# A change to a kernel

A Trainium2 kernel in Tile. Each change is traced through the code before it is run; then its result is given, and at the end why.

## The inputs

From the reference program:

~~~python
D_MODEL = 1024
BATCH = 1
SEQ = 1024
DEPTH = 1
HEAD_DIM = 64
D_MIX = D_MODEL
GDN_HEADS = (D_MIX // 2) // HEAD_DIM
GDN_WIDTH = GDN_HEADS * HEAD_DIM
SWA_Q_HEADS = (D_MIX - GDN_WIDTH) // HEAD_DIM
SWA_KV_HEADS = 2
SWA_GROUP = SWA_Q_HEADS // SWA_KV_HEADS
SWA_WIDTH = SWA_Q_HEADS * HEAD_DIM
SWA_KV_WIDTH = SWA_KV_HEADS * HEAD_DIM
WINDOW = 128
CONV_WIDTH = 4
CHUNK = 64
D_FF = ((8 * D_MODEL // 3 + 255) // 256) * 256
PROJ_WIDTH = 4 * GDN_WIDTH + 2 * GDN_HEADS + SWA_WIDTH + 2 * SWA_KV_WIDTH
EPS = 1e-6
kernel_name = 'hymba_gdn_swa_adaln'
_drawn_inputs = setup_inputs
def setup_inputs(seed: int = 0) -> dict:
    key = jax.random.key(seed)
    ks = jax.random.split(key, 20)
    f32 = jnp.float32
    nrm = lambda k, shape, scale: jax.random.normal(k, shape, f32) * scale
    gain = lambda k, shape: 1.0 + 0.1 * jax.random.normal(k, shape, f32)
    a_init = jax.random.uniform(ks[6], (DEPTH, GDN_HEADS), f32, 1.0, 16.0)
    dt = jnp.exp(jax.random.uniform(ks[7], (DEPTH, GDN_HEADS), f32, np.log(1e-3), np.log(1e-1)))
    return {
        'x': nrm(ks[0], (BATCH, SEQ, D_MODEL), 1.0),
        'c': nrm(ks[1], (BATCH, D_MODEL), 1.0),
        'w_ada': nrm(ks[2], (DEPTH, D_MODEL, 6 * D_MODEL), D_MODEL ** -0.5),
        'b_ada': nrm(ks[3], (DEPTH, 6 * D_MODEL), 0.1),
        'norm1_w': gain(ks[4], (DEPTH, D_MODEL)),
        'w_in': nrm(ks[5], (DEPTH, D_MODEL, PROJ_WIDTH), D_MODEL ** -0.5),
        'conv_w': nrm(ks[8], (DEPTH, CONV_WIDTH, 1, 3 * GDN_WIDTH), CONV_WIDTH ** -0.5),
        'a_log': jnp.log(a_init),
        'dt_bias': dt + jnp.log(-jnp.expm1(-dt)),
        'gdn_norm_w': gain(ks[9], (DEPTH, HEAD_DIM)),
        'q_norm_w': gain(ks[10], (DEPTH, HEAD_DIM)),
        'k_norm_w': gain(ks[11], (DEPTH, HEAD_DIM)),
        'sinks': nrm(ks[12], (DEPTH, SWA_Q_HEADS), 1.0),
        'w_out': nrm(ks[13], (DEPTH, D_MIX, D_MODEL), D_MIX ** -0.5),
        'norm2_w': gain(ks[14], (DEPTH, D_MODEL)),
        'w_gate': nrm(ks[15], (DEPTH, D_MODEL, D_FF), D_MODEL ** -0.5),
        'w_up': nrm(ks[16], (DEPTH, D_MODEL, D_FF), D_MODEL ** -0.5),
        'w_down': nrm(ks[17], (DEPTH, D_FF, D_MODEL), D_FF ** -0.5),
    }
def setup_inputs(seed=0):
    import zlib
    import numpy as np
    out = dict(_drawn_inputs(seed))
    spreads = {}
    factors = {'q_norm_w': 5.361, 'k_norm_w': 5.981, 'sinks': 26.984}
    for name, (base, spread) in spreads.items():
        noise = np.random.default_rng([zlib.crc32(name.encode()), seed]).standard_normal(out[name].shape)
        drawn = base * np.exp(spread * noise) if base else spread * noise
        out[name] = __import__('jax').numpy.asarray(drawn.astype(out[name].dtype))
    for name, factor in factors.items():
        out[name] = (out[name] * factor).astype(out[name].dtype)
    return out
~~~

## The kernel

This version passes the check below. Parts that the changes do not touch are left out, as marked.

~~~python
from contextlib import ExitStack
import concourse.bass as bass
import concourse.tile as tile
from concourse import mybir
from concourse.masks import make_identity
from concourse._compat import with_exitstack
F32 = mybir.dt.float32
F32R = mybir.dt.float32r
BF16 = mybir.dt.bfloat16
I32 = mybir.dt.int32
AF = mybir.ActivationFunctionType
ALU = mybir.AluOpType
AX = mybir.AxisListType
PSUM = bass.MemoryType.PSUM
P = 128
T = 1024
TH = 512
D = 1024
KT = D // P
H = 8
HD = 64
NB = T // P
FF = 2816
FF_CHUNKS = (6, 6, 6, 4)
ADA_TAGS = "bcd" * 5 + "bcde" * 4 + "d"
ADA_ITER = 14
ADA_DVE = ()
VISITS_A = (6, 4, 4, 4, 8, 12, 8, 4, 4, 6, 2, 10, 8, 2, 4, 2, 8, 10)
VISITS_B = (2, 4, 8, 7, 15, 16, 2, 14, 4)
WARM = (36, 16, 24, 8, 0)
START_FILL = 6
START_DVE = (0, 1, 2, 7)
LOADS = ((), (2,), (3,), (), (4,), (), (), (5,))
JOIN = (0, 0, 1, 2, 3)
POOL_AT = (("w2",), ("m3", "w3"), ("m4",), ("m5", "m6", "k0", "k1"), ("k2", "k3"), (), (), ())
POOL_AT = tuple(tuple((s[0], int(s[1])) for s in a) for a in POOL_AT)
PRELUDE = ((0, 'm'), (6, 'm'), (6, 'q2'), (2, 'm'))
GATE_HOOKS = 16
Q3_HOOKS = (0, 5)
GATE_FILL = 5
SWA_FROM = 10
SWA_HOOKS = 36
SWA_PIECES = 80
OUT_FROM = 29
EPS = 1e-6
NEG = -1.0e30
SMALL = 123
NSK = 272
@with_exitstack
def tile_hybrid_layer(
    ctx: ExitStack,
    tc: tile.TileContext,
    xT: bass.AP,
    small: bass.AP,
    rowvec: bass.AP,
    ada: bass.AP,
    ada2: bass.AP,
    wmain: bass.AP,
    wskv: bass.AP,
    wout: bass.AP,
    wgate: bass.AP,
    wup: bass.AP,
    wdown: bass.AP,
    yT: bass.AP,
):
    nc = tc.nc
    pe, dve, act, pool, sp = nc.tensor, nc.vector, nc.scalar, nc.gpsimd, nc.sync
    cp = ctx.enter_context(tc.tile_pool(name="cp", bufs=1))
    px = ctx.enter_context(tc.tile_pool(name="px", bufs=6))
    stacks = {"left": [], "right": []}
    def open_pool(name, bufs, side="left"):
        stacks[side].append(tc.alloc_tile_pool(name=name, bufs=bufs, side=side, reuse_waits="tile"))
        return stacks[side][-1]
    def close_pools(n, side="left"):
        for _ in range(n):
            stacks[side].pop().release()
    p16 = open_pool("p16", 4)
    p8 = open_pool("p8", 4)
    wp = open_pool("wp", 2)
    p4 = open_pool("p4", 2, "right")
    psp = ctx.enter_context(tc.tile_pool(name="psp", bufs=1, space=PSUM))
    P_BUFS = {"u": 2, "sw": 2, "q0": 1, "q1": 1, "qq": 2}
    def t4(name, shape=(P, T), tag=None, dt=F32):
        if tag is None:
            return px.tile(list(shape), dt, tag="s4", name=name)
        return (px if tag == "e" else p4).tile(list(shape), dt, tag="s4" + tag, name=name, bufs=2)
    def t2(name):
        return cp.tile([P, TH], F32, tag="scr", name=name, bufs=3)
    def bank(tag, name):
        return psp.tile([P, TH], F32, tag=tag, name=name, bufs=P_BUFS[tag])
    cnt = {"warm": 0, "sm": 0, "dense": 0, "all": 0}
    def sm(name, q=None):
        if q is None:
            q = cnt["sm"] % 4
            cnt["sm"] += 1
        return bank(("q0", "q1", "qq", "qq")[q], name)
    def dbank(name, tags=("u", "sw"), key="dense"):
        t = tags[cnt[key] % len(tags)]
        cnt[key] += 1
        return bank(t, name)
    def r(ap):
        return ap.bitcast(F32R)
    def bc(ap, shape):
        return ap.broadcast_to(list(shape))
    def half(hf):
        return slice(hf * TH, hf * TH + TH)
    ctx.enter_context(tc.manual_schedule(engines={mybir.EngineType.PE}))
    ident = cp.tile([P, P], F32, name="ident")
    make_identity(nc, ident)
    ones1 = cp.tile([P, 1], F32, name="ones1")
    pool.memset(ones1, 1.0)
    onesbd = cp.tile([P, P], F32, name="onesbd")
# ... lines 113 to 115 left out
    tribd = cp.tile([P, P], F32, name="tribd")
    pool.affine_select(out=tribd, in_=onesbd, compare_op=ALU.is_ge, fill=0.0, base=0,
                       pattern=[[1, P]], channel_multiplier=-1)
    cmask = cp.tile([P, HD], F32, name="cmask")
# ... lines 120 to 124 left out
    def load_x(hf):
        for k in range(KT):
            if k % 2 == 0:
                xt[k // 2, hf] = t4(f"xt{k}_{hf}", (P, 2, TH), tag="abad"[2 * hf + k // 4])
            done["x"] = sp.dma_start(out=xt[k // 2, hf][:, k % 2], in_=xT[k, :, half(hf)])
    def xs(k, hf):
        return xt[k // 2, hf][:, k % 2]
    sml = cp.tile([P, SMALL], F32, name="sml")
    sp.dma_start(out=sml, in_=small)
    load_x(0)
    rv = cp.tile([P, 24], F32, name="rv")
# ... lines 136 to 148 left out
    def rsqrt(out, x, n, name):
        tmp = cp.tile([P, 3, 32], F32, tag="rsq", name=f"rsq_{name}", bufs=2)
        y, t, hx = (tmp[:, i, 0:n] for i in range(3))
        dve.tensor_scalar(out=y.bitcast(I32), in0=x.bitcast(I32), scalar1=-0.5, scalar2=1597463007.0,
                          op0=ALU.mult, op1=ALU.add)
        dve.tensor_scalar(out=hx, in0=x, scalar1=-0.5, scalar2=None, op0=ALU.mult)
        for i in range(3):
            dve.tensor_tensor(out=t, in0=y, in1=y, op=ALU.mult)
            dve.tensor_tensor(out=t, in0=t, in1=hx, op=ALU.mult)
            last = dve.scalar_tensor_tensor(out=(out if i == 2 else y), in0=t, scalar=1.5, in1=y,
                                            op0=ALU.add, op1=ALU.mult)
        return last
    def split(hi, lo, src, eng):
        act.activation(out=r(hi), in_=src, func=AF.Copy)
        last = eng.tensor_tensor(out=r(lo), in0=src, in1=hi, op=ALU.subtract)
        if eng is pool:
            done["pool"] = last
    def wunit(src, name, kt=KT, eng=None, parts=None, raw=None, steps=1):
        if parts is None:
            w = wp.tile([P, 2, KT, P], F32, tag="w", name=name)
            parts = w[:, 0], w[:, 1]
        if raw is None:
            raw = wp.tile([P, KT, P], F32, tag="wr", name=name + "r")
        sp.dma_start(out=raw[:, 0:kt], in_=src)
        for i in range(steps):
            ks_ = slice(i * kt // steps, (i + 1) * kt // steps)
            split(parts[0][:, ks_], parts[1][:, ks_], raw[:, ks_], eng or pool)
        return parts
    def mm3(out, lhs, rhs, first, last):
        pe.matmul(out, lhsT=r(lhs[0]), rhs=r(rhs[0]), start=first, stop=False)
        pe.matmul(out, lhsT=r(lhs[0]), rhs=r(rhs[1]), start=False, stop=False)
        pe.matmul(out, lhsT=r(lhs[1]), rhs=r(rhs[0]), start=False, stop=last)
    def wpart(w, k):
        return w[0][:, k], w[1][:, k]
    def unit(ps, w, rhs, nk=KT):
        for k in range(nk):
            mm3(ps, wpart(w, k), rhs(k), k == 0, k == nk - 1)
            if k < nk - 1:
                yield
    def run(gen):
        for _ in gen:
            pass
    modc = cp.tile([P, 48], F32, name="modc")
    a1 = cp.tile([P, KT], F32, name="a1")
    a2 = cp.tile([P, KT], F32, name="a2")
# ... lines 194 to 199 left out
    def copy_cb():
        for g in range(2):
            act.activation(out=cb[:, half(g)], in_=ps_c[g], func=AF.Copy)
    def load_ada(u, tag=None):
        adat[u] = t4(f"ada{u}", tag=tag)
        done["ada"] = sp.dma_start(out=adat[u], in_=ada[u])
    def mod_col(u, eng=dve, bias=True):
        w = adat.pop(u)
        if eng is dve:
            dve.tensor_tensor_reduce(out=w, in0=w, in1=cb, scale=1.0, scalar=0.0, op0=ALU.mult, op1=ALU.add,
                                     accum_out=modc[:, u:u + 1])
        else:
            eng.tensor_tensor(out=w, in0=w, in1=cb, op=ALU.mult)
            act.activation(out=w, in_=w, func=AF.Copy, accum_out=modc[:, u:u + 1])
        if bias:
            dve.tensor_tensor(out=modc[:, u:u + 1], in0=modc[:, u:u + 1], in1=b_ada[:, u:u + 1], op=ALU.add)
    sel = cp.tile([P, 1], F32, name="sel")
# ... lines 217 to 219 left out
    ada_next = [16]
    def ada_load(tag):
        u = ada_next[0]
        ada_next[0] += 1
        adat[u] = t4(f"ada{u}", (P, KT, P), tag=tag)
        with tc.issue_after((done["kd"] if "kd" in done else done["x"]).ins):
            sp.dma_start(out=adat[u], in_=ada2[u - 16])
    def ada_gen(u0, q=None):
        ps = sm(f"ps_ada{u0}", q)
        for m in range(2):
            for n in (2 * m, 2 * m + 1):
                w = adat.pop(u0 + n)
                for k in range(KT):
                    g = k % 4
                    pe.matmul(ps[32 * g:32 * g + 32, n * P:(n + 1) * P], lhsT=bc(c_col[:, k:k + 1], (P, 32)), rhs=w[:, k],
                              start=k < 4, stop=k >= 4, tile_position=(0, 32 * g))
            yield
        row = t2(f"ada_row{u0}")
        act.activation(out=row, in_=ps, func=AF.Copy)
        yield
        for n in range(4):
            pe.matmul(ps[:, n:n + 1], lhsT=row[:, n * P:(n + 1) * P], rhs=sel, start=True, stop=True)
        dve.tensor_tensor(out=modc[:, u0:u0 + 4], in0=ps[:, 0:4], in1=b_ada[:, u0:u0 + 4], op=ALU.add)
        yield
    def rstd(ps, name):
        ms = cp.tile([P, 4], F32, tag="ms", name=f"ms_{name}", bufs=2)
        dve.tensor_scalar(out=ms, in0=ps[:, 0:4], scalar1=1.0 / D, scalar2=EPS, op0=ALU.mult, op1=ALU.add)
        rs = cp.tile([P, 4], F32, tag="rs", name=f"rs_{name}", bufs=2)
        rstd_done[name] = rsqrt(rs, ms, 4, name)
        return rs
    def rstd_row(rs, name, q=None):
        pr = sm(f"rowps_{name}", q)
        for i in range(4):
            pe.transpose(out=pr[:, i * P:(i + 1) * P], in_=bc(rs[:, i:i + 1], (P, P)), identity=ident)
        row = t2(f"row_{name}")
        done["row"] = act.activation(out=row, in_=pr, func=AF.Copy)
        return row
    rows, rstd_done = {}, {}
    ht = [p16.tile([P, 2, 2, T], F32, tag="s16", name=f"h{k}") for k in range(4)]
    def h_hl(hf):
        return lambda k: (ht[k // 2][:, k % 2, 0, half(hf)], ht[k // 2][:, k % 2, 1, half(hf)])
    def keep_warm(n):
        ps = sm(f"warm{cnt['warm']}", 3)
        cnt["warm"] += 1
        for _ in range(n):
            pe.transpose(out=ps[:, 0:P], in_=ident, identity=ident)
# ... lines 266 to 285 left out
    def modulate(hi, lo, out, x, row, a, sh, eng):
        if eng is dve:
            done["dve"] = dve.scalar_tensor_tensor(out=out, in0=x, scalar=a, in1=row, op0=ALU.mult, op1=ALU.mult)
            act.activation(out=r(hi), in_=out, func=AF.Identity, bias=sh)
            done["lo"] = dve.scalar_tensor_tensor(out=r(lo), in0=out, scalar=sh, in1=hi, op0=ALU.add, op1=ALU.subtract)
        else:
            done["pool"] = eng.tensor_tensor(out=out, in0=x, in1=row, op=ALU.mult)
            act.activation(out=r(hi), in_=out, func=AF.Identity, scale=a, bias=sh)
            act.activation(out=out, in_=out, func=AF.Identity, scale=a, bias=sh)
            done["lo"] = dve.tensor_tensor(out=r(lo), in0=out, in1=hi, op=ALU.subtract)
    def modulate1(k, hf, row):
        hi, lo = h_hl(hf)(k)
        modulate(hi, lo, xs(k, hf), xs(k, hf), row, a1[:, k:k + 1], modc[:, k:k + 1], dve if (k % 2 == 0 if hf else k in (0, 1, 2, 7)) else pool)
    ktok, vs, abt = None, None, cp.tile([P, NB, 16], F32, name="abt")
    def skv_mm(ps, i, k):
        hi, lo = h_hl(i // 4)(k)
        tk = slice((i % 4) * P, (i % 4) * P + P)
        mm3(ps[:, 0:NSK], (hi[:, tk], lo[:, tk]), (wk_hi[:, k], wk_lo[:, k]), k == 0, k == KT - 1)
    def skv_out(ps, i):
        act.activation(out=abt[:, i], in_=ps[:, 256:272], func=AF.Copy)
        act.activation(out=ktok[:, i], in_=ps[:, 0:128], func=AF.Copy)
        act.activation(out=vs[:, i], in_=ps[:, 128:256], func=AF.Copy)
    tails = cp.tile([P, 12, 3], F32, name="tails")
    kns, kq, vts = {}, {}, {}
    def conv(ps, out, ct, hf):
        w = convw[:, ct * 4:ct * 4 + 4]
        act.activation(out=out, in_=ps, func=AF.Copy, scale=w[:, 3:4])
        for d in (1, 2, 3):
            dve.scalar_tensor_tensor(out=out[:, d:], in0=ps[:, 0:TH - d], scalar=w[:, 3 - d:4 - d], in1=out[:, d:],
                                     op0=ALU.mult, op1=ALU.add)
        if hf == 0:
            dve.tensor_copy(out=tails[:, ct], in_=ps[:, TH - 3:TH])
        else:
            for d in (1, 2, 3):
                dve.scalar_tensor_tensor(out=out[:, 0:d], in0=tails[:, ct, 3 - d:3], scalar=w[:, 3 - d:4 - d],
                                         in1=out[:, 0:d], op0=ALU.mult, op1=ALU.add)
    def key_evac(p, hf, ps):
        if hf == 0:
            kns[p] = t4(f"kn{p}")
        out = kns[p][:, half(hf)]
        conv(ps, out, 4 + p, hf)
        act.activation(out=out, in_=out, func=AF.Silu)
    def query_evac(p, hf, ps):
        if hf == 0:
            kq[p] = p8.tile([P, NB, 256], F32, tag="s8", name=f"kq{p}")
        qt = t2(f"qt{p}_{hf}")
        conv(ps, qt, p, hf)
        act.activation(out=kq[p][:, 4 * hf:4 * hf + 4, 64:192], in_=qt.rearrange("p (b c) -> p b c", b=4), func=AF.Silu)
    def value_evac(p, hf, ps):
        if hf == 0:
            vts[p] = t4(f"v{p}")
        out = vts[p][:, half(hf)]
        conv(ps, out, 8 + p, hf)
        act.activation(out=out, in_=out, func=AF.Silu)
    ZD = tc.dram_tile([4, P, T], F32, name="ZD")
    def gate_evac(p, hf, ps):
        z = t2(f"z{p}_{hf}")
        act.activation(out=z, in_=ps, func=AF.Silu)
        sp.dma_start(out=ZD[p, :, half(hf)], in_=z)
    qss = {}
    def wquery_evac(p, hf, ps):
        if hf == 0:
            qss[p] = t4(f"qs{p}", tag="c")
        act.activation(out=qss[p][:, half(hf)], in_=ps, func=AF.Copy)
    BASE = {"gk": 0, "gq": 4, "gv": 8, "gz": 12, "sq": 16}
    EVAC = {"gk": key_evac, "gq": query_evac, "gv": value_evac, "gz": gate_evac, "sq": wquery_evac}
    def two_units(kinds, tags):
        w = [wunit(wmain[BASE[kind] + p], f"w_{kind}{p}") for kind, p in kinds]
        for hf in range(2):
            for i, (kind, p) in enumerate(kinds):
                yield from proj(kind, p, (hf,), w[i], tags)
    def proj(kind, p, halves=(0, 1), w=None, tags=("u", "sw")):
        if w is None:
            w = wunit(wmain[BASE[kind] + p], f"w_{kind}{p}_{halves[0]}")
        for hf in halves:
            ps = dbank(f"ps_{kind}{p}_{hf}", tags)
            yield from unit(ps, w, h_hl(hf))
            EVAC[kind](p, hf, ps)
            yield
    ATAG = ("ee", "cc", "dd", "ee", "cc", "dd", "ee", "cc")
    START = (("gk", 0), ("gk", 1), ("gq", 0), ("gq", 1))
    queue = {}
    def o(eng, fn, **kw):
        with ExitStack() as es:
            if eng in queue:
                es.enter_context(tc.issue_after(queue[eng].ins))
            queue[eng] = getattr(eng, fn)(**kw)
        return queue[eng]
    def load_pair(k):
        for u, tag in zip((k, k + 8), ATAG[k]):
            load_ada(u, tag)
    def start_col(u):
        w = adat.pop(u)
        o(dve, "tensor_tensor_reduce", out=w, in0=w, in1=cb, scale=1.0, scalar=0.0, op0=ALU.mult, op1=ALU.add,
          accum_out=modc[:, u:u + 1])
    def start_split(hi, lo, src):
        o(act, "activation", out=r(hi), in_=src, func=AF.Copy)
        done["pool"] = o(pool, "tensor_tensor", out=r(lo), in0=src, in1=hi, op=ALU.subtract)
    def halves(w):
        return (w[:, 0:4], w[:, 4:8])
    pre1 = cp.tile([P, KT], F32, name="pre1")
    o(dve, "scalar_tensor_tensor", out=pre1, in0=b_ada[:, 8:16], scalar=1.0, in1=n1w, op0=ALU.add, op1=ALU.mult)
    wg, w_raw = {}, {}
    for u in (0, 1):
        w = wp.tile([P, 2, KT, P], F32, tag="w", name=f"w_s{u}")
        wg[u] = w[:, 0], w[:, 1]
        w_raw[u] = wp.tile([P, KT, P], F32, tag="wr", name=f"w_s{u}r")
    w = p8.tile([P, 2, KT, P], F32, tag="s8", name="w_s2")
    wg[2] = w[:, 0], w[:, 1]
    wk_raw = p8.tile([P, KT, NSK], F32, tag="s8", name="wk_raw")
    wk_lo = p8.tile([P, KT, NSK], F32, tag="s8", name="wk_lo")
    wk_hi = p8.tile([P, KT, NSK], F32, tag="s8", name="wk_hi")
# ... lines 398 to 416 left out
    def load_w(u):
        if u == 4:
            sp.dma_start(out=wk_raw, in_=wskv)
        elif u == 5:
            with tc.issue_after(done["ada"].ins):
                load_x(1)
        else:
            sp.dma_start(out=w_raw[u], in_=wsrc[u])
# ... lines 425 to 445 left out
    def start_mm(u, k):
        if u < 4:
            mm3(ps_u[u], wpart(wg[u], k), h_hl(0)(k), k == 0, k == KT - 1)
        else:
            for i in range(3):
                skv_mm(ps_s[i], i, k)
# ... lines 452 to 467 left out
    def start_lo(k):
        hi, lo = h_hl(0)(k)
        x = xs(k, 0)
        if k in START_DVE:
            o(dve, "scalar_tensor_tensor", out=r(lo), in0=x, scalar=modc[:, k:k + 1], in1=hi, op0=ALU.add, op1=ALU.subtract)
        else:
            o(dve, "tensor_tensor", out=r(lo), in0=x, in1=hi, op=ALU.subtract)
    have = []
    for k in range(KT + 1):
        if k < KT:
# ... lines 478 to 482 left out
            for step in POOL_AT[k]:
                if step[0] == "w":
                    start_split(wg[step[1]][0], wg[step[1]][1], w_raw[step[1]])
                elif step[0] == "m":
                    o(pool, "tensor_tensor", out=xs(step[1], 0), in0=xs(step[1], 0), in1=rows[0], op=ALU.mult)
                else:
                    ks_ = slice(2 * step[1], 2 * step[1] + 2)
                    start_split(wk_hi[:, ks_], wk_lo[:, ks_], wk_raw[:, ks_])
        else:
            start_lo(k - 1)
            n1 = norm1_gen(1, 3)
            next(n1)
            ktok = t4("ktok", (P, NB, P))
            vs = t4("vs", (P, NB, P))
# ... lines 497 to 505 left out
        if k == KT - 1:
            for u in LOADS[7]:
                load_w(u)
    next(n1)
    with tc.issue_after(done["x"].ins):
        w_2 = [wunit(wmain[2], "w_gk2", parts=[t4(f"w_gk2{x}", (P, KT, P), tag="e") for x in "hl"]), wunit(wmain[6], "w_gq2")]
    def skv_unit(i):
        ps = dbank(f"ps_skv{i}")
        for k in range(KT):
            skv_mm(ps, i, k)
            if k < KT - 1:
                yield
        skv_out(ps, i)
        yield
# ... lines 520 to 522 left out
    for _ in range(START_FILL):
        next(first)
    next(n1)
    for k in range(KT):
        modulate1(k, 1, rows[1])
# ... lines 528 to 530 left out
    for i in range(3):
        skv_out(ps_s[i], i)
    def chain(*gens):
        for g in gens:
            yield from g
    def tok(name):
        return cp.tile([P, H, NB], F32, name=name)
    beta, ed = tok("beta"), tok("ed")
    gst = cp.tile([P, 4, 64], F32, name="gst")
    R = tc.dram_tile([4, 64, P], F32, name="R")
    Rd = tc.dram_tile([64, 2], F32, name="Rd")
    Rv = R.rearrange("q (h b) t -> q h (b t)", h=H)
    decbc = cp.tile([P, 4, 16], F32, name="decbc")
    def token_gen():
# ... lines 545 to 586 left out
        drow = cp.tile([P, 2], F32, name="drow")
# ... lines 588 to 595 left out
    def load_row(q, p, name):
        row = t4(name, tag="e")
        for j in range(2):
            sp.dma_start(out=row[j * 64:j * 64 + 64], in_=Rv[q, 2 * p + j].partition_broadcast(64))
        return row
    AQ = tc.dram_tile([H, NB, P, 2, HD], F32, name="AQ")
    KD = tc.dram_tile([NB, P, 512], F32, name="KD")
    BV = tc.dram_tile([NB, P, 512], F32, name="BV")
    KQ = tc.dram_tile([NB, P, 4, 256], F32, name="KQ")
    rnq = cp.tile([P, 4, 2, NB], F32, name="rnq")
    def tok_sumsq(src, out, name, q=(None, None), copy=None):
        for g in range(2):
            ps = sm(f"pst_{name}{g}", q[g])
            for i in range(4):
                pe.transpose(out=ps[:, i * P:(i + 1) * P], in_=src(4 * g + i), identity=ident)
            sq = t2(f"sq_{name}{g}")
            act.activation(out=sq, in_=ps, func=AF.Square)
            dve.tensor_reduce(out=out[:, :, 4 * g:4 * g + 4].rearrange("p j b -> p b j"),
                              in_=sq.rearrange("p (b j d) -> p b j d", b=4, j=2), axis=AX.X, op=ALU.add)
            if copy is not None:
                act.activation(out=copy[:, half(g)], in_=ps, func=AF.Copy)
    def scale_rows(x, src, name, q=(None, None)):
        wide = t4(f"wide_{name}", (P, NB, 2, HD), tag="d")
        srcb = bc(src.rearrange("p j b -> p b j").unsqueeze(3), (P, NB, 2, HD))
        for g in range(2):
            act.activation(out=wide[:, 4 * g:4 * g + 4], in_=srcb[:, 4 * g:4 * g + 4], func=AF.Copy)
        for g in range(2):
            ps = sm(f"psr_{name}{g}", q[g])
            for i in range(4):
                pe.transpose(out=ps[:, i * P:(i + 1) * P], in_=wide[:, 4 * g + i].rearrange("p j d -> p (j d)"),
                             identity=ident)
            dve.tensor_tensor(out=x[:, half(g)], in0=x[:, half(g)], in1=ps, op=ALU.mult)
    gtok = gst[:, 2].rearrange("p (h b) -> p h b", h=H)
    ees = {}
    def pair_stats(p):
# ... lines 631 to 640 left out
        st = cp.tile([P, 4, NB], F32, tag="st", name=f"st{p}", bufs=2)
# ... lines 642 to 645 left out
        rn = cp.tile([P, 4, NB], F32, tag="rn", name=f"rn{p}", bufs=2)
# ... lines 647 to 649 left out
        fk = cp.tile([P, 2, NB], F32, tag="fk", name=f"fk{p}", bufs=2)
# ... lines 651 to 654 left out
    def pair_rows(p, rn):
        kn = kns[p]
        scale_rows(kn, rn[:, 0:2], f"k{p}")
        nb_row = load_row(0, p, f"nbrow{p}")
        s8 = lambda ap: ap.rearrange("p (b s c) -> p b s c", b=NB, s=2)
        dve.tensor_tensor(out=kq[p].rearrange("p b (s c) -> p b s c", s=4)[:, :, 0:4:3], in0=s8(kn), in1=s8(nb_row),
                          op=ALU.mult)
# ... lines 662 to 684 left out
    def pair_gen(p):
        rn = pair_stats(p)
        yield
        pair_rows(p, rn)
        yield
        pair_products(p)
        yield
    XT = tc.dram_tile([P, 2, 32, 32], F32, name="XT")
    XN = tc.dram_tile([P, 32, 32], F32, name="XN")
# ... lines 694 to 704 left out
                dve.tensor_tensor(out=tv[g], in0=bc(L[:, i, i + 1:32].unsqueeze(1), (P, i, 31 - i)),
                                  in1=bc(L[:, 0:i, i:i + 1], (P, i, 31 - i)), op=ALU.mult)
            for g, L in enumerate(lanes):
                dve.tensor_tensor(out=L[:, 0:i, i + 1:32], in0=L[:, 0:i, i + 1:32], in1=tv[g], op=ALU.add)
        for g in range(2):
            dve.memset(lanes[g].rearrange("p a b -> p (a b)")[:, 0:1024:33], 1.0)
        xn_ = t4("xnat", (P, 32, 32), tag="a")
        dve.tensor_copy(out=xn_, in_=lanes[0].rearrange("p a b -> p b a"))
        for g in range(2):
            sp.dma_start(out=XT[:, g], in_=lanes[g])
        sp.dma_start(out=XN, in_=xn_)
    def value_gen(p):
        vt = vts.pop(p)
        bv = t4(f"bv{p}", (P, NB, 2, HD), tag="b")
        for g in range(2):
            pt = sm(f"pt_v{p}{g}")
            for i in range(4):
                b = 4 * g + i
                pe.transpose(out=pt[:, i * P:(i + 1) * P], in_=vt[:, b * P:(b + 1) * P], identity=ident)
            dve.tensor_tensor(out=bv[:, 4 * g:4 * g + 4], in0=pt.rearrange("p (b j d) -> p b j d", b=4, j=2),
                              in1=bc(beta[:, 2 * p:2 * p + 2, 4 * g:4 * g + 4].rearrange("p j b -> p b j").unsqueeze(3),
                                     (P, 4, 2, HD)), op=ALU.mult)
        sp.dma_start(out=BV[:, :, p * P:(p + 1) * P].rearrange("b s x -> s b x"), in_=bv.rearrange("p b j d -> p b (j d)"))
        yield
    wqk = cp.tile([P, 1], F32, name="wqk")
    dve.tensor_scalar(out=wqk, in0=qnw, scalar1=knw, scalar2=8.0, op0=ALU.mult, op1=ALU.mult)
    ks = []
    def key_gen():
        sqk = t4("sqk", (P, 16, HD), tag="c")
        kt3 = ktok.rearrange("p b (v d) -> p (b v) d", v=2)
        act.activation(out=sqk, in_=kt3, func=AF.Square)
        ssk = cp.tile([P, 16], F32, name="ssk")
        dve.tensor_reduce(out=ssk, in_=sqk, axis=AX.X, op=ALU.add)
        dve.tensor_scalar(out=ssk, in0=ssk, scalar1=HD * EPS, scalar2=None, op0=ALU.add)
        rnk = cp.tile([P, 16], F32, name="rnk")
        rsqrt(rnk, ssk, 16, "sk")
        rnk3 = rnk.rearrange("p (b v) -> p b v", v=2)
        for v in range(2):
            ks.append(p8.tile([P, 2, T], F32, tag="s8", name=f"ks{v}"))
            kdp = t4(f"kdp{v}", (P, NB, 2, HD), tag="c")
            for dup in range(2):
                pool.tensor_tensor(out=kdp[:, :, dup], in0=ktok[:, :, v * HD:(v + 1) * HD],
                                   in1=bc(rnk3[:, :, v:v + 1], (P, NB, HD)), op=ALU.mult)
            yield
            for g in range(2):
                ps = sm(f"ps_kd{v}{g}")
                for i in range(4):
                    b = 4 * g + i
                    pe.transpose(out=ps[:, i * P:(i + 1) * P],
                                 in_=kdp[:, b].rearrange("p u d -> p (u d)"), identity=ident)
                act.activation(out=r(ks[v][:, 0, half(g)]), in_=ps, func=AF.Copy, scale=wqk)
                dve.scalar_tensor_tensor(out=r(ks[v][:, 1, half(g)]), in0=ps, scalar=wqk, in1=ks[v][:, 0, half(g)],
                                         op0=ALU.mult, op1=ALU.subtract)
        yield
    PAIRS = [pair_gen(p) for p in range(4)]
    token, keys = token_gen(), key_gen()
    dense = chain(first, *(proj(kind, 2, (hf,), w_2[i]) for hf in range(2) for i, kind in enumerate(("gk", "gq"))), *(skv_unit(i) for i in range(4, NB)), proj("gk", 0, (1,)), proj("gq", 0, (1,)),
                  proj("gk", 1, (1,)), proj("gq", 1, (1,)), proj("gk", 3), proj("gq", 3),
                  *(proj("gv", p) for p in range(4)), *(proj("sq", p) for p in range(4)), proj("gz", 0, tags=("u",)), proj("gz", 1, tags=("u",)),
                  two_units((("gz", 2), ("gz", 3)), ("u",)))
    def fill(n):
        with tc.high_priority():
            for _ in range(n):
                next(dense, None)
    def val(p):
        run(value_gen(p))
    adas = [ada_gen(16 + 4 * i) for i in range(7)]
    adas = chain(*adas)
    for i in range(ADA_ITER):
        ada_load(ADA_TAGS[2 * i])
        ada_load(ADA_TAGS[2 * i + 1])
    for i in range(ADA_ITER):
        fill(VISITS_A[0])
        for _ in range(3 if i >= 4 else 0):
            next(adas, None)
    run(adas)
    next(token)
    p0, p1, p2, p3 = PAIRS
    for n, visit in zip(VISITS_A[1:], (token, token, p2, p0, p2, p0, p2, p1, p0, keys, p1, p3, keys, p1, keys, p3, p3)):
        fill(n)
        with tc.high_priority():
            next(visit)
    with tc.high_priority():
        solve()
    QS = tc.dram_tile([2, 4, P, T], F32R, name="QS")
    def wquery_gen(p):
        q = qss.pop(p)
        st = cp.tile([P, 2, NB], F32, tag="stq", name=f"stq{p}", bufs=2)
        tok_sumsq(lambda b: q[:, b * P:(b + 1) * P], st, f"sq{p}", (2, 3))
        for j in range(2):
            dve.tensor_scalar(out=st[:, j], in0=st[:, j], scalar1=HD * EPS, scalar2=SLOPE(2 * p + j) ** 2,
                              op0=ALU.add, op1=ALU.mult)
        rn = cp.tile([P, 2, NB], F32, tag="rnq_", name=f"rnq{p}", bufs=2)
        rsqrt(rn.rearrange("p a b -> p (a b)"), st.rearrange("p a b -> p (a b)"), 16, f"s{p}")
        yield
        scale_rows(q, rn, f"s{p}", (2, 3))
        qh, ql = (t4(f"q{x}{p}", tag="d") for x in "hl")
        act.activation(out=r(qh), in_=q, func=AF.Copy)
        pool.tensor_tensor(out=r(ql), in0=q, in1=qh, op=ALU.subtract)
        pool.dma_start(out=QS[0, p], in_=r(qh))
        pool.dma_start(out=QS[1, p], in_=r(ql))
        yield
    SLOPE = lambda hh: 2.0 ** -(hh + 1)
    base = cp.tile([P, 256], F32, name="base")
    basei = t2("basei")[:, 0:256].bitcast(I32)
    pool.iota(basei, pattern=[[1, 256]], base=-P, channel_multiplier=-1)
    pool.tensor_copy(out=base, in_=basei)
    pool.affine_select(out=base, in_=base, compare_op=ALU.is_ge, fill=NEG, base=P, pattern=[[-1, 256]], channel_multiplier=1)
    pool.affine_select(out=base, in_=base, compare_op=ALU.is_gt, fill=NEG, base=0, pattern=[[1, 256]], channel_multiplier=-1)
    slopes = cp.tile([P, H], F32, name="slopes")
    for g in range(2):
        for n in range(4):
            pool.memset(slopes[:, 4 * g + n:4 * g + n + 1], SLOPE(4 * g + 2 * (n % 2) + n // 2))
    queries = [wquery_gen(p) for p in range(4)]
    q0, q1, q2, q3 = queries
    values = [value_gen(p) for p in range(4)]
    v0, v1, v2, v3 = values
    for n, visit in zip(VISITS_B, (v0, v1, v2, v3, q0, q0, q1, q1, q2)):
        fill(n)
        next(visit)
        if visit is v3:
            for i in range(32 - 2 * ADA_ITER):
                ada_load("b")
            adas = ada_gen(48 - 4, 2)
        elif visit in queries:
            next(adas, None)
    dve.scalar_tensor_tensor(out=a2, in0=modc[:, 32:40], scalar=1.0, in1=n2w, op0=ALU.add, op1=ALU.mult)
    mixed = {}
    def mixed_tile(grp, hf):
        if (grp, hf) not in mixed:
            mixed[grp, hf] = p16.tile([P, 4, 2, TH], F32, tag="s16", name=f"mix{grp}_{hf}")
        return mixed[grp, hf]
    def put_mixed(grp, b, src, eng, blks=slice(0, 4)):
        m = mixed_tile(grp, b // 4)
        bs = slice((b % 4) * P, (b % 4) * P + P)
        split(m[:, blks, 0, bs], m[:, blks, 1, bs], src, eng)
    S = [cp.tile([P, 4, P], F32, name=f"S{i}") for i in range(2)]
    for s_ in S:
        pool.memset(s_, 0.0)
    XTv = XT.rearrange("(q h b) g r c -> q b g r h c", q=2, h=H)
    XNv = XN.rearrange("(q h b) r c -> q b r h c", q=2, h=H)
    rvt = t4("rvt", (P, 2, 512))
    txs = []
    for i in range(2):
        tx = t4(f"tx{i}", (P, H, P), tag="b")
        txs.append(tx)
        for par in range(2):
            pool.memset(tx[par * 64 + 32:par * 64 + 64, :, 0:32], 0.0)
    def merge(b):
        aqb = t4(f"aqb{b}", (P, H, 2, HD), tag="a")
        sp.dma_start(out=aqb, in_=AQ[:, b].rearrange("h p x c -> p h x c"))
        tx = txs[b % 2]
        for par in range(2):
            r0 = par * 64
            for g in range(2):
                sp.dma_start(out=tx[r0 + g * 32:r0 + g * 32 + 32, :, g * 32:g * 32 + 32], in_=XTv[par, b, g])
            sp.dma_start(out=tx[r0:r0 + 32, :, 64:96], in_=XNv[par, b])
        yield
        ps = sm(f"psm{b}", 2)
        for par in range(2):
            r0 = par * 64
            r1 = r0 + 32
            for h in range(H):
                pe.matmul(ps[r1:r1 + 32, h * 32:h * 32 + 32], lhsT=aqb[r0:r0 + 32, h, par, 32:64],
                          rhs=tx[r0:r0 + 32, h, 64:96], start=True, stop=True, tile_position=(r0, r1))
        for par in range(2):
            r1 = par * 64 + 32
            act.activation(out=tx[r1:r1 + 32, :, 96:128], in_=ps[r1:r1 + 32, 0:256].rearrange("p (h c) -> p h c", h=H),
                           func=AF.Copy)
        yield
        ps = sm(f"psn{b}", 2)
        for par in range(2):
            r0 = par * 64
            r1 = r0 + 32
            for h in range(H):
                pe.matmul(ps[r0:r0 + 32, h * 32:h * 32 + 32], lhsT=tx[r1:r1 + 32, h, 96:128],
                          rhs=tx[r1:r1 + 32, h, 32:64], start=True, stop=True, tile_position=(r1, r0))
        for par in range(2):
            r0 = par * 64
            act.activation(out=tx[r0:r0 + 32, :, 32:64], in_=ps[r0:r0 + 32, 0:256].rearrange("p (h c) -> p h c", h=H),
                           func=AF.Copy)
        mg[b] = aqb, tx
        yield
    blk = {}
    def scan_chunk(c):
        b, par = c // 2, c % 2
        if par == 0:
            kvq = p8.tile([P, 4, 512], F32, tag="s8", name=f"kvq{b}")
            sp.dma_start(out=kvq[:, 0], in_=KD[b])
            sp.dma_start(out=kvq[:, 1], in_=BV[b])
            kqb = kvq[:, 2:4].rearrange("p a (i x) -> p (a i) x", i=2)
            sp.dma_start(out=kqb, in_=KQ[b])
# ... lines 897 to 900 left out
        on = zon[:, 1].rearrange("p a t -> p (a t)")
# ... lines 902 to 933 left out
    def scan_out(b):
        zon, po = blk.pop(b)[2:4]
        z, on = zon[:, 0], zon[:, 1].rearrange("p a t -> p (a t)")
# ... lines 937 to 939 left out
        so = cp.tile([P, H], F32, tag="so", name=f"so{b}", bufs=2)
        dve.tensor_reduce(out=so, in_=sq.rearrange("p (h d) -> p h d", h=H), axis=AX.X, op=ALU.add)
        rq = rnq[:, :, :, b].rearrange("p a j -> p (a j)")
        t1 = cp.tile([P, H], F32, tag="t1", name=f"t1_{b}", bufs=2)
# ... lines 944 to 946 left out
        fo = cp.tile([P, H], F32, tag="fo", name=f"fo{b}", bufs=2)
# ... lines 948 to 964 left out
    def swa_a(b, g):
# ... lines 966 to 974 left out
        st = cp.tile([P, 6, 4], F32, tag="sst", name=f"sst{b}{g}", bufs=3)
# ... lines 976 to 1020 left out
    def swa_o(b, g):
        nx = 1 if b == 0 else 2
        blk0 = 0 if b == 0 else b - 1
        pT = pTs.pop((b, g))
        ps = sm(f"psO{b}{g}", 2)
        for j in range(2):
            js = slice(j * 64, j * 64 + 64)
            for x in range(nx):
                pe.matmul(ps[js, 0:256], lhsT=vs[:, blk0 + x, g * HD:(g + 1) * HD],
                          rhs=pT[:, x, 2 * j:2 * j + 2], start=(x == 0), stop=(x == nx - 1))
        with tc.high_priority():
            put_mixed(1, b, ps[:, 0:256].rearrange("p (a t) -> p a t", a=2), dve, slice(2 * g, 2 * g + 2))
    mg = {}
    def swa_gen():
        seq = [(b, g) for b in range(NB) for g in range(2)]
        for i in range(len(seq) + 3):
            st = None
            if i < len(seq):
                for st in swa_a(*seq[i]):
                    if st is None:
                        yield
            if i >= 3:
                swa_o(*seq[i - 3])
            if st is not None:
                swa_e(*seq[i], *st)
            yield
# ... lines 1047 to 1051 left out
    def x1(dt, hf):
        return x1p[dt // 2, hf][:, dt % 2]
    def out_proj(hf):
        for dt in range(KT):
# ... lines 1056 to 1063 left out
            if dt == 0:
                ssum2[hf] = cp.tile([P, TH], F32, tag="ssum2", name=f"ssum2_{hf}")
# ... lines 1066 to 1074 left out
    def norm2_gen(hf):
        ps = sm(f"ssps2{hf}", 2)
        for i in range(4):
            pe.matmul(ps[:, i:i + 1], lhsT=ssum2[hf][:, i * P:(i + 1) * P], rhs=ones1, start=True, stop=True)
        rs = rstd(ps, f"n2{hf}")
        yield
        rows[2 + hf] = rstd_row(rs, f"n2{hf}", 2)
        yield
    def modulated(out, k, hf, eng):
        x, row, a, sh = x1(k, hf), rows[2 + hf], a2[:, k:k + 1], modc[:, 24 + k:25 + k]
        if eng is dve:
            dve.scalar_tensor_tensor(out=out, in0=x, scalar=a, in1=row, op0=ALU.mult, op1=ALU.mult)
            act.activation(out=out, in_=out, func=AF.Identity, bias=sh)
        else:
            pool.tensor_tensor(out=out, in0=x, in1=row, op=ALU.mult)
            act.activation(out=out, in_=out, func=AF.Identity, scale=a, bias=sh)
    def first_half():
        for i, k in enumerate((0, 1, 2, 3, 4, 5, 6, 7)):
            if k % 2 == 0:
                b8 = p8.tile([P, 2, 2, TH], F32, tag="s8", name=f"B1_{k}")
            B1[k], f1[k] = (b8[:, k % 2, 0], b8[:, k % 2, 1]), x1(k, 0)
            modulated(f1[k], k, 0, (dve, pool)[k % 2])
            split(B1[k][0], B1[k][1], f1[k], dve)
    def second_half():
        for n in ("T2", "T3", "T1", "T4"):
            t = p16.tile([P, 4, 2, TH], F32, tag="s16", name=n)
            for i in range(4):
                T_[n, i] = t[:, i, 0], t[:, i, 1]
        for i in range(4):
            b = p22.tile([P, 2, TH], F32, tag="b", name=f"B22_{i}")
            T_["B22", i] = b[:, 0], b[:, 1]
            b12, b22, b3 = x1(i, 1), x1(i + 4, 1), t2(f"b3_{i}")
            b11, b21 = f1[i], f1[i + 4]
            modulated(b12, i, 1, dve)
            modulated(b22, i + 4, 1, dve)
            dve.tensor_tensor(out=b3, in0=b22, in1=b12, op=ALU.subtract)
            dve.tensor_tensor(out=b12, in0=b12, in1=b11, op=ALU.subtract)
            dve.tensor_tensor(out=b11, in0=b22, in1=b12, op=ALU.subtract)
            dve.tensor_tensor(out=b21, in0=b21, in1=b11, op=ALU.subtract)
            for n, src in (("T2", b11), ("T3", b3), ("T1", b12), ("T4", b21), ("B22", b22)):
                split(T_[n, i][0], T_[n, i][1], src, dve)
            yield
    swa, out0 = swa_gen(), out_proj(0)
    paced = {"swa": 0, "out": 0}
    def pace(name, gen, n):
        while paced[name] < n:
            next(gen, None)
            paced[name] += 1
    first = merge(0)
    for n, visit in PRELUDE:
        fill(n)
        next({"m": first, "q2": q2, "q3": q3}[visit])
    for c in range(2 * NB):
        b = c // 2
        if c % 2 == 0 and b + 1 < NB:
            mgen = merge(b + 1)
            next(mgen)
        if c % 2 == 0 and b:
            ogen = scan_out(b - 1)
            next(ogen)
        hooks = scan_chunk(c)
        for hook in range(3):
            with tc.high_priority():
                next(hooks)
            at = 3 * c + hook
            if at < GATE_HOOKS:
                fill(GATE_FILL)
            if at in Q3_HOOKS:
                next(q3)
            pace("swa", swa, SWA_PIECES * (at - SWA_FROM) // SWA_HOOKS)
            pace("out", out0, 2 * (at - OUT_FROM))
            if b + 1 < NB and (c % 2 == 0 and hook == 2 or c % 2 == 1 and hook == 1):
                next(mgen)
            if b and (c % 2 == 0 and hook == 2 or c % 2 == 1 and hook == 0):
                next(ogen)
    run(hooks)
    ogen = scan_out(NB - 1)
    next(ogen)
    next(ogen)
    for _ in range(12):
        next(out0, None)
    next(ogen)
    run(swa)
    run(out0)
    close_pools(1, "right")
    rpre = open_pool("rpre", 2, "right")
    p22 = open_pool("p22", 4, "right")
    out1, n2 = out_proj(1), norm2_gen(0)
    for _ in range(7):
        next(out1)
    next(n2)
    for _ in range(11):
        next(out1)
    next(n2)
    first_half()
    run(out1)
    n2 = norm2_gen(1)
    ALL = ("u", "sw", "q0", "q1", "u", "sw", "qq", "qq")
    NP = FF // P // 2
    XD = tc.dram_tile([NP, 2, P, TH], F32, name="XD")
    AD = tc.dram_tile([P, NP, 7, TH], F32, name="AD")
    SD = tc.dram_tile([4, P, 4, NP, P], F32, name="SD")
    SRC = (wgate, wup)
    def fbank(name):
        return dbank(name, ALL, "all")
    def mm_block(ps, lhs, rhs, n, first=True):
        for i in range(n):
            (wh, wl), (xh, xl) = lhs(i), rhs(i)
            kw = {} if first else {"skip_group_check": True}
            pe.matmul(ps, lhsT=r(wh), rhs=r(xh), start=first and i == 0, stop=False, **kw)
            pe.matmul(ps, lhsT=r(wh), rhs=r(xl), start=False, stop=False, **kw)
            pe.matmul(ps, lhsT=r(wl), rhs=r(xh), start=False, stop=i == n - 1, **kw)
    def weights1(p, a):
        w = wp.tile([P, 2, KT, P], F32, tag="w", name=f"w{a}_{p}")
        raw = wp.tile([P, KT, P], F32, tag="wr", name=f"w{a}_{p}r")
        for j in range(2):
            sp.dma_start(out=raw[:, 4 * j:4 * j + 4], in_=SRC[j][2 * p][:, 4 * a:4 * a + 4])
        for j in range(2):
            js = slice(4 * j, 4 * j + 4)
            split(w[:, 0, js], w[:, 1, js], raw[:, js], pool)
        return w
    def down_sums(d, k0, k1):
        t = rpre.tile([P, NP, P], F32, tag="r", name=f"sd{d}_{k0}")[:, 0:8].rearrange("p (a k) n -> p a k n", a=4)
        n = k1 - k0
        sp.dma_start(out=t[:, :, 0:n], in_=wdown[d][:, :, k0:k1])
        a11, a12, a21, a22 = (t[:, i, 0:n] for i in range(4))
        dve.tensor_tensor(out=a22, in0=a21, in1=a22, op=ALU.add)
        dve.tensor_tensor(out=a21, in0=a11, in1=a21, op=ALU.subtract)
        dve.tensor_tensor(out=a11, in0=a22, in1=a11, op=ALU.subtract)
        dve.tensor_tensor(out=a12, in0=a12, in1=a11, op=ALU.subtract)
        sp.dma_start(out=SD[d][:, :, k0:k1], in_=t[:, :, 0:n])
    sums = [(d, k0, min(k0 + 2, NP)) for d in range(4) for k0 in range(0, NP, 2)]
    second = second_half()
    for p in range(NP):
        w = [weights1(p, a) for a in range(2)]
        ps = {}
        for a in range(2):
            for j in range(2):
# ... lines 1213 to 1219 left out
                if (p, a, j) in ((0, 0, 0), (1, 0, 1)):
                    next(n2, None)
        av = t2(f"av{p}")
        act.activation(out=av, in_=ps[0], func=AF.Silu)
        dve.tensor_tensor(out=av, in0=ps[1], in1=av, op=ALU.mult)
        sp.dma_start(out=AD[:, p, 0], in_=av)
        with tc.issue_after(done["X"].ins):
            down_sums(*sums.pop(0))
            if 2 <= p < 6:
                next(second)
    close_pools(2)
    wg2 = open_pool("wg2", 10)
    ev = open_pool("ev", 1)
    def weights2(p):
        src, out = {}, {}
        for j in range(2):
            wa, wb, ws = (px.tile([P, 2, 4, P], F32, tag="s4", name=f"w{x}{j}_{p}") for x in "abs")
# ... lines 1237 to 1244 left out
        for j, n in ORDER:
            w = wg2.tile([P, 2, 4, P], F32, tag="w", name=f"w{n}{j}_{p}")
# ... lines 1247 to 1249 left out
    RIGHT = {"S2": "T2", "S3": "T3", "S1": "T1", "A22": "T4", "S4": "B22"}
    ORDER = [(j, n) for pair in (("S2", "S3"), ("S1",), ("A22",), ("S4",)) for j in range(2) for n in pair]
    w = weights2(0)
    for p in range(NP):
        ops = ev.tile([P, 6, TH], F32, tag="ops", name=f"ops{p}")
        b21, b22, t1_, t2_, t3_, t4_ = (ops[:, i] for i in range(6))
        b12 = t2(f"b12d_{p}")
        sg = ev.tile([P, 3, TH], F32, tag="sg", name=f"sg{p}")
# ... lines 1258 to 1292 left out
    def load_x1(i, hf):
        x1r[i, hf] = t4(f"x1r{i}_{hf}", (P, 2, TH))
        sp.dma_start(out=x1r[i, hf], in_=X1[i, hf])
    xr = lambda dt, hf: x1r[dt // 2, hf][:, dt % 2]
    def slices(n, i0, t, raw):
        m = t.shape[1]
        sp.dma_start(out=raw, in_=AD[:, i0:i0 + m, n])
        out = []
        for i in range(m):
            split(t[:, i, 0], t[:, i, 1], raw[:, i], dve)
            out.append((t[:, i, 0], t[:, i, 1]))
        return out
    sets = [0]
    def right(n):
        out, k = [], sets[0]
        sets[0] += 1
        tiles = []
        for i in range(3 if k % 2 == 0 else 1):
            t = p16.tile([P, 4, 2, TH], F32, tag="s16", name=f"t{k}_{i}")
            tiles += [t[:, a:a + 1] for a in range(4)]
        if k % 2:
            for i in range(7):
                t = (sr if i < 4 else sl).tile([P, 1, 2, TH], F32, tag="t", name=f"t{k}_{i + 4}")
                tiles.append(t)
        for i in range(NP):
# ... lines 1318 to 1321 left out
            else:
                raw = (rpre if i % 5 < 2 else sl).tile([P, 1, TH], F32, tag="tr", name=f"t{k}_{i}r")
            out += slices(n, i, tiles[i], raw)
        return out
    def left(src, name):
        raw = rpre.tile([P, NP, P], F32, tag="r", name=f"r{name}")
        sp.dma_start(out=raw, in_=src)
        out = []
        for k0 in range(0, NP, 4):
            n = min(4, NP - k0)
            w = wg2.tile([P, 2, 4, P], F32, tag="w", name=f"w{name}_{k0}")
            split(w[:, 0, 0:n], w[:, 1, 0:n], raw[:, k0:k0 + n], pool)
            out += [(w[:, 0, k], w[:, 1, k]) for k in range(n)]
        return lambda i: out[i]
# ... lines 1336 to 1341 left out
    U = [u4[d // 2][:, d % 2] for d in range(4)]
    g2 = lambda dt: modc[:, 40 + dt:41 + dt]
    def add_x(dt, hf, src):
        x = xr(dt, hf)
        dve.scalar_tensor_tensor(out=x, in0=src, scalar=g2(dt), in1=x, op0=ALU.mult, op1=ALU.add)
    def out_y(dt, hf):
        sp.dma_start(out=yT[dt, :, half(hf)], in_=xr(dt, hf))
    banks = {}
    def last(name, t, src, key, first, after):
        rhs = rhs0 if t == 0 else right(t)
        for d in range(4):
            w = left(src(d), f"{name}{d}")
            if first:
                banks[key, d] = fbank(f"ps_{name}{d}")
            mm_block(banks[key, d], w, lambda i: rhs[i], NP, first)
            after(d, banks[key, d])
# ... lines 1358 to 1360 left out
    def after_p2(d, ps):
        add_x(d, 0, ps)
        out_y(d, 0)
# ... lines 1364 to 1368 left out
    def after_p6(d, ps):
        dve.tensor_tensor(out=U[d], in0=ps, in1=U[d], op=ALU.add)
        add_x(d, 1, U[d])
        add_x(d + 4, 0, U[d])
    last("P6", 4, lambda d: SD[d][:, 0], 6, True, after_p6)
    def after_p7(d, ps):
        dve.tensor_tensor(out=U[d], in0=ps, in1=U[d], op=ALU.add)
        add_x(d + 4, 1, U[d])
    last("P7", 5, lambda d: SD[d][:, 2], 7, True, after_p7)
    def after_p4(d, ps):
        add_x(d + 4, 0, ps)
        out_y(d + 4, 0)
    last("P4", 6, lambda d: wdown[d][:, 3], 7, False, after_p4)
    def after_p5(d, ps):
        add_x(d + 4, 1, ps)
        out_y(d + 4, 1)
    last("P5", 3, lambda d: SD[d][:, 3], 5, True, after_p5)
    def after_p3(d, ps):
        add_x(d, 1, ps)
        out_y(d, 1)
# ... lines 1389 to 1391 left out
def kernel(**inputs):
# ... lines 1393 to 1398 left out
    def cols(v, n):
        return v.reshape(n, P).T
    def tiles(w):
        k, n = w.shape
        return w.reshape(k // P, P, n // P, P).transpose(2, 1, 0, 3)
# ... lines 1404 to 1424 left out
    for name, a in parts.items():
        a = _np.ascontiguousarray(a)
        arrays[f"in_{name}_dram"] = a
        args.append(nc.dram_tensor(f"in_{name}_dram", a.shape, _mybir.dt.from_np(a.dtype), kind="ExternalInput").ap())
    args.append(nc.dram_tensor("out_0_dram", (KT, P, T), _mybir.dt.float32, kind="ExternalOutput").ap())
# ... lines 1430 to 1435 left out
~~~

## The check

Each version is built for the chip and then run in the instruction-level simulator with its race detector on. The run must end, and the outputs must be finite and agree with the reference within bounds. A version can fail by a data race, a semaphore race, a deadlock, NaN or inf, wrong values, a read of memory that it has not written, or a refusal by the build. The simulator fills memory that was never written with NaN and refuses most reads of bytes that still belong to an earlier tile. Tile gives a tile its slot at its first write; tiles of one tag take their slots in the order in which the code first writes them, while other ready work may be reordered; a deadlock over slots is found when the kernel is built. The race detector takes semaphore waits and drains, with what follows from them, as order. Queue order serves between TensorE's matmuls and transposes, except in the row-tile case below; on another engine it does not order a compute instruction's write after an earlier compute instruction's read, whatever the distance. It also counts as data races, when nothing orders them, two engines on one PSUM bank and 32-partition quadrant, reads included; two matmuls from different row tiles of one tiling mode into one bank and quadrant; and two Pool instructions in which different Q7 cores both read or both write the same 16 partitions, the cores being counted from each operand's start partition. A wait on an engine's compute instruction covers its earlier compute instructions. Most reads of SBUF or PSUM bytes last written under another tensor's name are refused, padding included.

## Change 1, to the kernel above

~~~diff
--- before.py
+++ after.py
@@ -38,6 +38,7 @@
 GATE_HOOKS = 16
 Q3_HOOKS = (0, 5)
 GATE_FILL = 5
+ADA_HOOKS = (2, 3, 4, 6)
 SWA_FROM = 10
 SWA_HOOKS = 36
 SWA_PIECES = 80
@@ -826,8 +827,6 @@
             for i in range(32 - 2 * ADA_ITER):
                 ada_load("b")
             adas = ada_gen(48 - 4, 2)
-        elif visit in queries:
-            next(adas, None)
     dve.scalar_tensor_tensor(out=a2, in0=modc[:, 32:40], scalar=1.0, in1=n2w, op0=ALU.add, op1=ALU.mult)
     mixed = {}
     def mixed_tile(grp, hf):
@@ -1141,6 +1140,8 @@
                 fill(GATE_FILL)
             if at in Q3_HOOKS:
                 next(q3)
+            if at in ADA_HOOKS:
+                next(adas)
             pace("swa", swa, SWA_PIECES * (at - SWA_FROM) // SWA_HOOKS)
             pace("out", out0, 2 * (at - OUT_FROM))
             if b + 1 < NB and (c % 2 == 0 and hook == 2 or c % 2 == 1 and hook == 1):
~~~

### Trace

1. The diff, hunk by hunk.
 - Hunk 1 adds the tuple `ADA_HOOKS = (2, 3, 4, 6)`. It touches no memory.
 - Hunk 2 removes `next(adas, None)` after each query visit in the VISITS_B loop. This concerns the generator `ada_gen(48 - 4, 2)`: tiles ada44 to ada47, PSUM tile `ps_ada44` (tag "qq"), one "scr" row, and `modc[:, 44:48]`.
 - Hunk 3 calls `next(adas)` in the scan loop when `at` is 2, 3, 4 or 6.

2. Does the generator yield often enough for a bare `next`? `ada_gen` yields after m=0, after m=1, after the `row` copy, and after the `dve.tensor_tensor` into modc. That is four yields for four hooks, so no StopIteration arises. Before the change five query visits followed v3 (q0, q0, q1, q1, q2), and the fifth call fell on an exhausted generator, which `None` absorbed. With `at = 3 * c + hook`, the hooks are c=0 hook 2, c=1 hooks 0 and 1, and c=2 hook 0. This closes.

3. Is `modc[:, 44:48]` read before hook 6? `a2` reads columns 32 to 39, which the earlier chain of seven generators wrote (16 to 43). `modulated` reads 24 to 31. `g2` reads 40 to 47, and only in the closing phase. The four moved columns are therefore still written ahead of their reader in code order.

4. Can "qq" with two buffers carry `ps_ada44` over four hooks? Merge's `psm`/`psn` and q3's visit at hook 5 also take "qq". The old order already had `scale_rows` take two "qq" tiles while `ps_ada44` was held between its m=0 and m=1, so the remaining slot can serve short-lived tiles in turn. Whether the scan holds another "qq" tile across hooks depends on lines left out (scan_chunk, scan_out). This point stays open.

5. Where do the weights live? `ada_load("b")` calls `t4(..., tag="b")`, which goes to `p4` with tag "s4b" and `bufs=2`. The loop `range(32 - 2 * ADA_ITER)` is range(4), because ADA_ITER is 14. Four tiles, ada44, 45, 46 and 47, are first written by DMA at v3, in that order, over two slots. ada44 and ada45 take the slots after the bv tiles free them. ada46 and ada47 need the slots of 44 and 45, which are released only after the m=0 matmuls (n = 0, 1). ada46 and ada47 are released only after the m=1 matmuls (n = 2, 3).

6. Who asks for "s4b" next? After VISITS_B the code has `tx = t4(f"tx{i}", (P, H, P), tag="b")` for i = 0 and 1, first written by `pool.memset(tx[par * 64 + 32:par * 64 + 64, :, 0:32], 0.0)`. Tiles of one tag get their first writes in code order, so tx0 and tx1 come after ada44 to ada47. Before the change m=0 and m=1 ran at the two q0 visits, ahead of all use of tx. Now m=0 is at hook 2 and m=1 at hook 3, so tx0 cannot have a slot until an m=1 matmul group has finished.

7. Does TensorE need tx0 earlier than hook 3? `first = merge(0)` is advanced by PRELUDE at three 'm' entries, all before the scan loop. Its first step loads `aqb0` and DMAs into `txs[0]`. Its second step issues `pe.matmul(ps[r1:r1 + 32, ...], lhsT=aqb[...], rhs=tx[r0:r0 + 32, h, 64:96], ...)`. These matmuls precede the ada m=0 matmuls in the code.

8. Could TensorE take the ada matmuls first? The kernel enters `tc.manual_schedule(engines={mybir.EngineType.PE})`, so TensorE keeps the code's order. The Trainium skill's tensor-engine page says only LDWEIGHTS is pulled ahead and MATMULs start and complete in program order. Hence the cycle: merge(0)'s matmul waits for the DMA of `XNv` into tx0; tx0 waits for a slot held by ada46 or ada47, which wait for ada44 and ada45; those wait for matmuls queued on TensorE behind merge(0)'s matmul. Nothing in the cycle can move.

9. Could a different slot break the cycle? `bufs=2` is fixed in `t4`; `p4` closes only at `close_pools(1, "right")`, after the scan; and tag "e" alone goes to `px`. No other "s4b" slot exists. Other ready work cannot release the ada tiles, because only those matmuls read them.

10. Forecast. The result range and yield count hold, and the "qq" question is merely possible. The "s4b" cycle is certain on every schedule that keeps TensorE's code order, and slot deadlocks are found when the kernel is built. The version should fail with a deadlock over tag "s4b" between ada44 to ada47 and tx0, at merge(0).

Verdict before the run: it deadlocks (chance of passing: 3 in 100).

### Result

The version deadlocked.

~~~text
DeadlockException: Deadlock detected!
Tile t1_2_4229 (needed by I-4230, InstTensorTensor from kernel.py::943) is waiting for a slot of tag 't1' of pool 'cp' (bufs=2); all of that tag's slots are held by t1_0_3616, t1_1_3894.
Tile kvq2_3913 (needed by I-3914, InstDMACopy from kernel.py::892) is waiting for a slot of tag 's8' of pool 'p8' (bufs=4); all of that tag's slots are held by ks0_2078, ks1_2259, kvq0_3274, kvq1_3635.
Tile aqb2_3603 (needed by I-3604, InstDMACopy from kernel.py::854) is waiting for a slot of tag 's4a' of pool 'p4' (bufs=2); all of that tag's slots are held by aqb0_3146, aqb1_3266.
Tile ada46_2808 (needed by I-2809, InstDMACopy from kernel.py::227) is waiting for a slot of tag 's4b' of pool 'p4' (bufs=2); all of that tag's slots are held by ada44_2804, ada45_2806.
Tile w_gz2_3495 (needed by I-3498, InstActivation from kernel.py::163) is waiting for a slot of tag 'w' of pool 'wp' (bufs=2); all of that tag's slots are held by w_gz0_0_3161, w_gz1_0_3302.
Tile w_o00r_4977 (needed by I-4978, InstDMACopy from kernel.py::173) is waiting for a slot of tag 'wr' of pool 'wp' (bufs=2); all of that tag's slots are held by w_gz2r_3496, w_gz3r_3501.
If the tiles on a line above must be live at the same time, raise bufs= for their tag or give some of them another tag.
  line 1431, in kernel: with _tile.TileContext(nc, schedule_with_timeline_sim=True) as tc:
~~~

## Trying a fix

Steps 5 to 8 found it: `ada46_2808` waits in the message for the "s4b" slots of `ada44_2804` and `ada45_2806`. Both weight matmul groups must precede merge(0)'s first matmul on TensorE. Step 4's doubt is met by giving the held bank tag "sw".

~~~diff
--- before.py
+++ after.py
@@ -35,9 +35,9 @@
 POOL_AT = (("w2",), ("m3", "w3"), ("m4",), ("m5", "m6", "k0", "k1"), ("k2", "k3"), (), (), ())
 POOL_AT = tuple(tuple((s[0], int(s[1])) for s in a) for a in POOL_AT)
-PRELUDE = ((0, 'm'), (6, 'm'), (6, 'q2'), (2, 'm'))
+PRELUDE = ((0, 'm'), (2, 'a'), (2, 'a'), (2, 'm'), (6, 'q2'), (2, 'm'))
 GATE_HOOKS = 16
 Q3_HOOKS = (0, 5)
 GATE_FILL = 5
-ADA_HOOKS = (2, 3, 4, 6)
+ADA_HOOKS = (2, 3)
 SWA_FROM = 10
 SWA_HOOKS = 36
@@ -227,5 +227,5 @@
             sp.dma_start(out=adat[u], in_=ada2[u - 16])
     def ada_gen(u0, q=None):
-        ps = sm(f"ps_ada{u0}", q)
+        ps = bank(q, f"ps_ada{u0}") if q else sm(f"ps_ada{u0}")
         for m in range(2):
             for n in (2 * m, 2 * m + 1):
@@ -827,5 +827,5 @@
             for i in range(32 - 2 * ADA_ITER):
                 ada_load("b")
-            adas = ada_gen(48 - 4, 2)
+            adas = ada_gen(48 - 4, "sw")
     dve.scalar_tensor_tensor(out=a2, in0=modc[:, 32:40], scalar=1.0, in1=n2w, op0=ALU.add, op1=ALU.mult)
     mixed = {}
@@ -1123,5 +1123,5 @@
     for n, visit in PRELUDE:
         fill(n)
-        next({"m": first, "q2": q2, "q3": q3}[visit])
+        next({"m": first, "a": adas, "q2": q2, "q3": q3}[visit])
     for c in range(2 * NB):
         b = c // 2
~~~

Two prelude visits read ada44 to ada47 before any matmul needs tx0, so "s4b" drains. Two hooks keep the row copy and the selector matmuls in the scan, and the four calls match the four yields. The bank is held on "sw", where dense work can use the other slot and the window work starts only at hook 10. Left-out scan lines might need "sw" or three "scr" tiles, which is the remaining risk. Chance of passing: 80 in 100.

The patched version passed the check.

The run confirms that reading the four ada tiles before merge(0)'s matmul cures the fault; it was not run on a chip. Hooks 4 and 6 are given up, and two of the four steps run before the scan loop. The move to "sw" rests on left-out lines and was not tested alone. "must precede" holds while these tiles keep tag "b" with two slots. "the window work starts only at hook 10": at hook 10 `pace` asks for 0 pieces, so it starts at hook 11.

## Why change 1 failed

Two rules decide it. Tiles of one tag are first written in the order of the code, which the check's text states, and TensorE keeps the code's order, which `manual_schedule` sets. Before the change `next(adas, None)` at the two q0 visits issued both groups of weight matmuls in the VISITS_B loop, ahead of `PRELUDE` and so of every matmul that reads a `tx` tile.

On a chip. The build stops while the instructions are being ordered, so no program exists and nothing reaches a chip.

The trace in hindsight. Steps 5 to 8 decided it and hold. The message shows the slot half directly; it does not print `tx0`.

Step 9's "tag "e" alone goes to `px`" holds only among the lettered tags: `t4` with no tag also returns a `px` tile, under "s4". The count of two "s4b" slots stands.

Step 4 rested on left-out lines of `scan_chunk` and `scan_out` and stayed open. The message has no PSUM line, but the build stopped first. The patched version holds the bank under "sw" and ends its use at hook 3, so no run shows whether "qq" could have carried it through hook 6.

To carry over. When a change moves the readers of tiles later, list every later tile of the same tag and find the first instruction that needs one on an engine that keeps the code's order, here TensorE. If that instruction precedes the moved readers on that engine and the slots are too few, the build deadlocks.
